# A change to a kernel

A Trainium2 kernel in raw Bass. Each change is traced through the code before it is run; then its result is given, and at the end why.

## The inputs

From the reference program:

~~~python
D_MODEL = 1024
BATCH = 1
SEQ = 256
DEPTH = 2
D_FF = 2816
NORM_EPS = 1e-6
LRU_WIDTH = 512
LRU_HEADS = 8
LRU_HEAD_DIM = LRU_WIDTH // LRU_HEADS
LRU_CONV_WIDTH = 4
LRU_C = 8.0
MLA_HEADS = 8
QK_NOPE_DIM = 64
QK_ROPE_DIM = 32
V_HEAD_DIM = 64
Q_LORA_RANK = 384
KV_LORA_RANK = 256
ROPE_THETA = 10000.0
Q_BLOCK = 128
CONV_CH = 512
CONV_WIDTH = 31
N_BRANCH = 3
IN_A = 2 * LRU_WIDTH
IN_B = Q_LORA_RANK + KV_LORA_RANK + QK_ROPE_DIM
IN_C = 2 * CONV_CH
IN_G = N_BRANCH * D_MODEL
D_IN = IN_A + IN_B + IN_C + IN_G
MAX_POS_OFFSET = 4096
HEAD_DIM = 64
FOX_HEADS = 4
NSA_HEADS = 8
NSA_KV_GROUPS = 2
DIL_HEADS = 4
MIX_WIDTH = (FOX_HEADS + NSA_HEADS + DIL_HEADS) * HEAD_DIM
DIL_PATTERNS = ((128, 1), (512, 4), (2048, 16))
ROPE_THETA_2 = 500000.0
ROPE_DIM = HEAD_DIM // 4
CMP_BLOCK = 32
CMP_STRIDE = 16
CMP_HIDDEN = 4 * HEAD_DIM
SEL_BLOCK = 64
SEL_TOPK = 16
NSA_WINDOW = 512
CONV_WIDTH_2 = 3
RMS_EPS = 1e-6
NEG_INF = -1e30
FORCE_SCORE = 1e9
N_IN = sum(IN_SPLITS)
def setup_inputs(seed=0):
    out = dict(first_inputs(seed))
    for name, value in second_inputs(seed + 1).items():
        if name != "x":
            out[name + "_2"] = value
    return out
def setup_inputs(seed=0):
    import zlib
    import numpy as np
    out = dict(_drawn_inputs(seed))
    spreads = {}
    factors = {'ffn1_norm': 3.328,
     'lru_b_gate': 32.303,
     'q_norm': 8.0,
     'kv_norm': 5.043,
     'conv_ln_g': 2.842,
     'ffn2_norm': 3.959,
     'b_nsa_gate_2': 8.0,
     'cmp_pos_k_2': 4.987,
     'conv_b_2': 4.937,
     'conv_ln_b': 5.925,
     'conv_b_out': 3.657}
    for name, (base, spread) in spreads.items():
        noise = np.random.default_rng([zlib.crc32(name.encode()), seed]).standard_normal(out[name].shape)
        drawn = base * np.exp(spread * noise) if base else spread * noise
        out[name] = __import__('jax').numpy.asarray(drawn.astype(out[name].dtype))
    for name, factor in factors.items():
        out[name] = (out[name] * factor).astype(out[name].dtype)
    return out
~~~

## The kernel

This version passes the check below. Parts that the changes do not touch are left out, as marked.

~~~python
import concourse.bass as bass
from concourse import mybir
from contextlib import ExitStack
import numpy as np
F32 = mybir.dt.float32
F32R = mybir.dt.float32r
I32 = mybir.dt.int32
ACT = mybir.ActivationFunctionType
ALU = mybir.AluOpType
AX = mybir.AxisListType
T = 256
P = 128
D = 1024
KT = D // P
DEPTH = 2
# ... lines 16 to 22 left out
FFN_AHEAD = 4
# ... lines 24 to 56 left out
CONST, NCONST = columns([("ones", P), ("ident", P), ("causal", 384), ("freq1", 1), ("phase1", 1), ("eps", 1), ("tiny", 1),
# ... lines 58 to 85 left out
FREER = dict(pb="a", pc="v", pa="a", stat_lat="a", uq="v", uk="a", uv="a", lr="a", li="a", S="v", T="a", V="v",
             A="v", C="a", B="v", O="v", stat_mu="v", stat_ln="a", stat="a", up="v", down="v") | {("pa", 0): "v", ("pa", 1): "v"}
FIXED_BANK = dict(stat_lat=7, stat_mu=7, stat_ln=7, stat=7, T=6, V=7)
class Groups:
    def __init__(self, steps, freer=FREER, fixed=FIXED_BANK):
        self.mark, self.bank, self.freer = {}, {}, {}
        marks = 0
# ... lines 93 to 98 stand in the diff
                continue
            if kind.startswith("up"):
                main, bank = i % 4, i % 4
            elif kind.startswith("down"):
                bank = 2 + i % 2
                main = 3
            elif kind == "S":
                bank = 4 + i % 2
            elif kind == "cmp":
# ... lines 108 to 124 left out
        self.marks, self.last = marks, last
class Signal:
    def __init__(self, sem, per, ahead=0):
        self.sem, self.per, self.ahead = sem, per, ahead
# ... lines 129 to 136 left out
    last = {("lr", 0): ("li", 1), ("uq", 0): ("uq", 1), ("uq", 2): ("uq", 3), ("uk", 0): ("uv", 1)}
# ... lines 138 to 142 left out
FOX_HEADS, NSA_HEADS, DIL_HEADS, HD = 4, 8, 4, 64
GROUPS = 2
ATTN_SCALE = HD ** -0.5
CMP_BLOCK, CMP_STRIDE = 32, 16
N_CMP = (T - CMP_BLOCK) // CMP_STRIDE + 1
SLOT = 16
# ... lines 149 to 151 left out
VB_COLS = 288
KC, VC, NQ, KS, KW, FQ, FK, DQ, DK, FGATE = 0, 1, 2, 6, 7, 8, 10, 12, 14, 16
F_TILES = [(2 * i, 2 * i + 1) for i in range(8)] + [(16,)]
ROTATED = {0: (KC,), 1: (2, 3), 2: (4, 5), 3: (KS, KW), 6: (12, 13), 7: (14, 15)}
HEADS2 = [(kind, i, e) for i in range(4) for e in range(2) for kind in ("sel", "win")] \
    + [(kind, i, e) for kind in ("fox", "dil") for i in range(2) for e in range(2)]
NSA_LAST = 16
LAST_OF_TILE = {n for n in range(16) if n % 4 == 3} | {n for n in range(16, 24) if n % 2}
# ... lines 160 to 185 stand in the diff
UNIT_ORDER2 = [g for g in STEPS2 if g[0] in ("f", "va", "vb", "ca", "cmp", "O")]
UNIT_BLOCKS2 = dict(f=16, va=16, vb=4 * VB_COLS // P, ca=16, cmp=16, O=16)
UNITS2 = [8 if u == ("f", 8) else UNIT_BLOCKS2[u[0]] for u in UNIT_ORDER2] + FFN_UNITS
FFN2_AT = len(UNIT_ORDER2)
UNIT_OF2 = {u: n for n, u in enumerate(UNIT_ORDER2)}
def layer_steps2():
    return (STEPS2[:2] + [("stat", 0)] + STEPS2[2:] + [("stat", 1)] + [("up0", j) for j in range(2)] + [("stat", 2)] + [("up0", j) for j in range(2, FT)]
            + [("down0", t) for t in range(KT)] + [("stat", 3)])
def used_marks2(mark):
    both = {("va", 0): ("va", 1), ("vb", 0): ("vb", 1)}
# ... lines 196 to 205 left out
LAYER2_AT = [DEPTH * len(UNITS1) + l * len(UNITS2) for l in range(DEPTH)]
def build(nc, io):
    with ExitStack() as ctx:
        def sbuf(name, shape, dt=F32, stack=ctx):
            return stack.enter_context(nc.sbuf_tensor(name, shape, dt))
# ... lines 211 to 218 left out
        scr = sbuf("scr", [P, KT, T])
# ... lines 220 to 227 left out
        ident = const[:, CONST["ident"]:CONST["ident"] + P]
# ... lines 229 to 276 left out
        with ExitStack() as phase:
# ... lines 278 to 282 left out
            h1 = sbuf("h1", [P, 4, 2 * SLOT], F32, phase)
            h_rep = sbuf("h_rep", [P, 2, 4, 2 * SLOT], F32, phase)
            k_cmp = sbuf("k_cmp", [P, 2 * SLOT], F32, phase)
            v_cmp = sbuf("v_cmp", [P, HD], F32, phase)
            v_own = sbuf("v_own", [P, NSA_HEADS, HD], F32, phase)
            h1_rows = v_own[:].rearrange("p (a h) d -> p a (h d)", a=2)
            p_cmp = sbuf("p_cmp", [P, 2 * NSA_HEADS, SLOT], F32, phase)
# ... lines 290 to 298 stand in the diff
            win_hi = sbuf("win_hi", [P, WIN], F32R, phase)
            win_lo = sbuf("win_lo", [P, WIN], F32R, phase)
            o2_hi = sbuf("o2_hi", [P, 8, T], F32R, phase)
            o2_lo = sbuf("o2_lo", [P, 8, T], F32R, phase)
            decay = sbuf("decay", [FOX_HEADS, 5, T], F32, phase)
        merged = scr
        banks = [ctx.enter_context(nc.psum_tensor(f"bank{b}", [P, 512], F32)) for b in range(8)]
# ... lines 306 to 315 left out
        class Work:
# ... lines 317 to 323 left out
            def done(self, layer, group, more=0):
                return self.done_sem(layer, self.g.mark[group] + more)
# ... lines 326 to 344 left out
            def freed_sem(self, group):
                return self.freed[self.g.freer[group][0]].sem
# ... lines 347 to 417 left out
        n2 = Norms("2", 4, 2)
# ... lines 419 to 423 left out
        rotated = signal("rotated", 6)
        win_cleared = signal("win_cleared", 1)
        win_copied = signal("win_copied", 1)
        win_made = signal("win_made", 1)
        win_hi_ready = signal("win_hi_ready", 1)
        win_split = signal("win_split", 1)
# ... lines 430 to 439 left out
        max2_ready = signal("max2_ready", len(HEADS2))
        exp2_ready = signal("exp2_ready", len(HEADS2))
        sums2_ready = signal("sums2_ready", len(HEADS2))
        probs2_ready = signal("probs2_ready", len(HEADS2))
# ... lines 444 to 452 left out
        def load_unit(sp, s, src, more=0):
# ... lines 454 to 456 left out
            sp.dma_start(raw[:, s % RAW_SLOTS, 0:n], src).then_inc(stream.raw_full[s % RAW_SLOTS].sem, 16)
        def split_hi(act, s, more=0, half=0):
# ... lines 459 to 463 left out
            act.activation(w_hi[:, s % SPLIT_SLOTS, 0:n], raw[:, s % RAW_SLOTS, 0:n], ACT.Copy).then_inc(stream.hi_ready.sem, 1)
        def split_lo(dve, s, more=0):
            n = stream.units[s] * P
            dve.wait_ge(stream.hi_ready.sem, more + (s + 1))
            dve.tensor_tensor(w_lo[:, s % SPLIT_SLOTS, 0:n], raw[:, s % RAW_SLOTS, 0:n],
                              w_hi[:, s % SPLIT_SLOTS, 0:n].bitcast(F32), ALU.subtract).then_inc(stream.lo_ready.sem, 1)
        def weights_ready(pe, s, more=0):
            pe.wait_ge(stream.lo_ready.sem, more + (s + 1))
        class Splitter:
            def __init__(self, one, units):
                self.one, self.next, self.units = one, 0, units
            def until(self, s):
                while self.next <= min(s, self.units - 1):
                    self.one(self.next)
                    self.next += 1
# ... lines 479 to 503 left out
        def by_tiles(pe, work, l, groups, tile_ready, tile_used=None, stat_after=None, stat=None):
# ... lines 505 to 525 left out
        def norm_pe(pe, work, nm, l, n, tokens=False):
            pe.wait_ge(*nm.sq_summed(l, KT * n + KT))
            pe.wait_ge(*work.bank_free(l, ("stat", n)))
# ... lines 529 to 531 left out
            pe.wait_ge(*nm.sq_ready(l, KT * n + KT))
# ... lines 533 to 538 left out
        def norm_act_root(act, work, nm, l, n, into, width=T):
            act.preload_act_table_set(LOG_EXP)
            act.wait_ge(*work.done(l, ("stat", n)))
            act.activation(into[:, 0:width], work.out(("stat", n))[:, 0:width], ACT.Ln, scale=1.0 / D, bias=eps_col)
            act.drain().then_inc(work.freed_sem(("stat", n)), 1)
            act.activation(into[:, 0:width], into[:, 0:width], ACT.Exp, scale=-0.5).then_inc(nm.std_ready.sem, 1)
# ... lines 545 to 548 left out
        def raw_high(act, nm, t, gain):
            act.activation(h_hi[:, t], x[:, t], ACT.Identity, scale=gain).then_inc(nm.h_hi_ready.sem, 1)
        def raw_low(dve, nm, l, m, t, gain):
            dve.wait_ge(*nm.h_hi_ready(l, t + (KT * m + 1)))
            dve.scalar_tensor_tensor(h_lo[:, t], x[:, t], gain, h_hi[:, t].bitcast(F32), ALU.mult,
                                     ALU.subtract).then_inc(nm.h_ready.sem, 1)
        def scale_x(pool, nm, l, std_at):
            pool.wait_ge(*nm.std_ready(l, std_at))
            for t in range(KT):
                pool.tensor_tensor(scr[:, t], x[:, t], rinv[:, 0:T], ALU.mult).then_inc(nm.x_scaled.sem, 1)
        def true_high(act, nm, l, gain, work, last_raw):
            for t in range(KT):
                act.wait_ge(*nm.x_scaled(l, t + 1))
                act.wait_ge(*(nm.raw_used(l, t + 1) if t < KT - 1 else work.done(l, last_raw)))
                act.activation(h_hi[:, t], scr[:, t], ACT.Identity, scale=gain(t)).then_inc(nm.true_hi_ready.sem, 1)
# ... lines 564 to 568 left out
        def square(act, nm, l, k, src, parity):
            act.wait_ge(*nm.sq_summed(l, k - 2))
            act.activation(sq[:, parity], src, ACT.Square).then_inc(nm.sq_ready.sem, 1)
# ... lines 572 to 583 left out
        def ffn_pe(pe, work, nm, l, w, at, n, m, hidden, raw_units):
            up, down = f"up{w}", f"down{w}"
# ... lines 586 to 633 left out
        def ffn_act(act, l, w, at, then, split):
            up, down, work = f"up{w}", f"down{w}", work1
# ... lines 636 to 663 left out
        def ffn_dve(dve, l, w, at, n, then, split):
            up, down, work = f"up{w}", f"down{w}", work1
# ... lines 666 to 708 left out
        def load_loop(sp, src, at, count, skip=0):
# ... lines 710 to 729 left out
        def softmax_dve_max(dve, work, l, g, scale, bias, probs, row, parity, signal_):
            dve.wait_ge(*work.done(l, g))
            dve.scalar_tensor_tensor(probs[:, parity, :], work.out(g)[:, 0:384], scale, bias, ALU.mult,
                                     ALU.add).then_inc(work.freed_sem(g), 1)
            dve.drain()
            dve.tensor_reduce(row[:, 8 * parity:8 * parity + 1], probs[:, parity, 0:P], AX.X, ALU.max, negate=True)
            dve.tensor_reduce(row[:, 8 * parity + 1:8 * parity + 2], probs[:, parity, P:384], AX.X, ALU.max,
                              negate=True).then_inc(signal_.sem, 1)
        def softmax_act_exp(act, probs, row, parity, ready, signal_):
            act.wait_ge(*ready)
            act.activation(probs[:, parity, 0:P], probs[:, parity, 0:P], ACT.Exp, bias=row[:, 8 * parity:8 * parity + 1],
                           accum_out=row[:, 8 * parity + 2:8 * parity + 3])
            act.activation(probs[:, parity, P:384], probs[:, parity, P:384], ACT.Exp,
                           bias=row[:, 8 * parity + 1:8 * parity + 2],
                           accum_out=row[:, 8 * parity + 3:8 * parity + 4]).then_inc(signal_.sem, 1)
        def due(i, heads):
            return ([i - 1] if i else []) + ([i] if i == heads - 1 else [])
        def softmax_dve_sums(dve, row, parity, ready, signal_, gates=None):
            dve.wait_ge(*ready)
            inv = row[:, 8 * parity + 4:8 * parity + 6]
            last = dve.reciprocal(inv, row[:, 8 * parity + 2:8 * parity + 4])
            if gates is not None:
                dve.drain()
                last = dve.tensor_tensor(inv, inv, gates, ALU.mult)
            last.then_inc(signal_.sem, 1)
        def softmax_act_norm(act, probs, row, parity, ready, signal_):
            act.wait_ge(*ready)
            act.activation(probs[:, parity, 0:P], probs[:, parity, 0:P], ACT.Identity,
                           scale=row[:, 8 * parity + 4:8 * parity + 5])
            act.activation(probs[:, parity, P:384], probs[:, parity, P:384], ACT.Identity,
                           scale=row[:, 8 * parity + 5:8 * parity + 6]).then_inc(signal_.sem, 1)
# ... lines 761 to 764 left out
        BRANCH_VEC = dict(A=0, C=16, B=8)
# ... lines 766 to 864 left out
        def mixer1_act(act, l, split):
            work, at1 = work1, LAYER1_AT[l] + MIX1_AT
            for kind, i in EVAC1:
# ... lines 868 to 877 left out
                if kind == "pb":
                    act.wait_ge(*work.done(l, g))
                    for half in range(2):
                        t, src = 2 * i + half, out[:, half * T:half * T + T]
# ... lines 882 to 908 left out
                elif kind == "pa":
# ... lines 910 to 913 left out
                    else:
                        act.wait_ge(*work.done(l, g))
                        act.activation(pad_r[:, i, LRU_TAPS - 1:], out[:, 0:T], ACT.Identity, bias=col("b_pa", i))
                        act.activation(gelu[:, i], out[:, T:2 * T], ACT.Gelu_apprx_tanh,
                                       bias=col("b_pa", 4 + i)).then_inc(work.freed_sem(g), 1)
# ... lines 919 to 931 left out
                elif kind in ("lr", "li"):
                    act.wait_ge(*work.done(l, g))
                    into, bias = (r_g, "lru_br") if kind == "lr" else (i_g, "lru_bi")
# ... lines 935 to 954 left out
                elif kind == "T":
                    act.wait_ge(*work.done(l, g))
                    if i >= 2:
                        act.wait_ge(*work.done(l, ("V", i // 2 - 1)))
                    act.activation(probs_t1[:, i % 2, :], out[:, 0:384], ACT.Copy).then_inc(work.freed_sem(g), 1)
                elif kind == "V":
                    act.wait_ge(*work.done(l, g))
                    act.activation(o1_hi[:, i], out[:, 0:T], ACT.Copy).then_inc(o_hi_ready.sem, 1)
                elif kind in ("A", "B", "C"):
                    n = "ABC".index(kind) * KT + i
                    act.wait_ge(*work.done(l, g))
                    if n >= 2:
                        act.wait_ge(*merge_step(l, n - 1))
                    last = act.activation(gate[:, i % 2], out[:, 0:T], ACT.Tanh, scale=0.5,
                                          bias=derived[:, BRANCH_VEC[kind] + i:BRANCH_VEC[kind] + i + 1])
                    if kind == "C":
                        act.activation(y_b[:, i % 2], out[:, T:2 * T], ACT.Identity,
                                       bias=col("b_pw", i)).then_inc(work.freed_sem(g), 1)
                        act.wait_ge(*merge_step(l, n + 1))
                        act.activation(m_hi[:, i], merged[:, i], ACT.Copy).then_inc(m_hi_ready.sem, 1)
# ... lines 975 to 977 left out
                elif kind == "stat_ln":
                    act.preload_act_table_set(LOG_EXP)
                    act.wait_ge(*work.done(l, g))
                    act.activation(std[:], out[:, 0:T], ACT.Ln, scale=1.0 / 512, bias=eps_col)
                    act.drain().then_inc(work.freed_sem(g), 1)
                    act.activation(std[:], std[:], ACT.Exp, scale=-0.5).then_inc(ln_std.sem, 1)
# ... lines 984 to 988 left out
                    act.activation(cv_hi[:], conv[:], ACT.Copy).then_inc(cv_hi_ready.sem, 1)
# ... lines 990 to 1027 left out
        def mixer1_dve(dve, l, split):
# ... lines 1029 to 1044 left out
            def low_merged(i):
                dve.wait_ge(*m_hi_ready(l, i + 1))
                dve.tensor_tensor(m_lo[:, i], merged[:, i], m_hi[:, i].bitcast(F32), ALU.subtract).then_inc(m_split.sem, 1)
# ... lines 1048 to 1050 left out
            for kind, i in EVAC1:
# ... lines 1052 to 1055 left out
                if kind == "pa":
# ... lines 1057 to 1070 left out
                    if i < RAW_UNITS1:
                        dve.wait_ge(*work.done(l, g))
                        dve.tensor_tensor(pad_r[:, i, LRU_TAPS - 1:], out[:, 0:T], rinv[:, 0:T], ALU.mult)
                        dve.tensor_tensor(gelu[:, i], out[:, T:2 * T], rinv[:, 0:T], ALU.mult).then_inc(work.freed_sem(g), 1)
# ... lines 1075 to 1086 left out
                elif kind == "pb" and i == 0:
                    dve.wait_ge(*xa_hi_ready(l, 1))
                    dve.tensor_tensor(xa_lo[:], xa[:], xa_hi[:].bitcast(F32), ALU.subtract).then_inc(xa_split.sem, 1)
                elif g == ("li", 1):
                    dve.wait_ge(*decay_ready(l, 1))
                    dve.tensor_tensor(r_g[:], ratio, r_g[:], ALU.subtract).then_inc(ratio_ready.sem, 1)
# ... lines 1093 to 1102 left out
                elif kind == "stat_lat":
# ... lines 1104 to 1111 left out
                    dve.tensor_tensor(lat_lo[:], lat[:], lat_hi[:].bitcast(F32), ALU.subtract).then_inc(lat_split.sem, 1)
                    dve.wait_ge(*ya_hi_ready(l, 1))
                    dve.tensor_tensor(ya_lo[:], xa[:], ya_hi[:].bitcast(F32), ALU.subtract).then_inc(ya_split.sem, 1)
                elif kind == "pc":
                    dve.wait_ge(*sig_ready(l, i + 1))
                    dve.scalar_tensor_tensor(glu[:, i, CONV_TAPS - 1:], out[:, 0:T], col("b_pc", i), gate[:, i % 2],
                                             ALU.add, ALU.mult).then_inc(work.freed_sem(g), 1)
# ... lines 1119 to 1124 left out
                elif kind == "uq":
# ... lines 1126 to 1132 left out
                    dve.tensor_tensor(b, view[96:128], trig1[96:128].unsqueeze(1).to_broadcast([32, 2, T]),
                                      ALU.mult).then_inc(work.freed_sem(g), 1)
# ... lines 1135 to 1139 left out
                elif kind == "S":
                    if i >= 2:
                        dve.wait_ge(*work.done(l, ("T", i - 2)))
# ... lines 1143 to 1145 left out
                elif kind == "V":
                    dve.wait_ge(*o_hi_ready(l, i + 1))
                    dve.tensor_tensor(o1_lo[:, i], out[:, 0:T], o1_hi[:, i].bitcast(F32), ALU.subtract).then_inc(work.freed_sem(g), 1)
                elif kind in ("A", "B", "C"):
                    if kind == "A":
                        convolve(TAPS_AT[kind])
                        dve.wait_ge(*gate_ready(l, i + 1))
                        dve.scalar_tensor_tensor(merged[:, i], gate[:, i % 2], 1.0, out[:, T:2 * T], ALU.add,
                                                 ALU.mult).then_inc(work.freed_sem(g), 1)
# ... lines 1155 to 1162 left out
                    else:
                        dve.wait_ge(*gate_ready(l, KT + i + 1))
                        dve.scalar_tensor_tensor(sq[:, i % 2], gate[:, i % 2], 1.0, out[:, T:2 * T], ALU.add,
                                                 ALU.mult).then_inc(work.freed_sem(g), 1)
                    dve.drain()
                    dve.tensor_tensor(merged[:, i], merged[:, i], sq[:, i % 2], ALU.add).then_inc(merge_step.sem, 1)
                    if kind == "B":
                        split.until(at1 + UNIT_OF[g] + AHEAD)
                        convolve(TAPS_AT[kind] if i < MU_AFTER - 1 else 4 * CONV_TAPS)
                        if i == KT - 1:
                            dve.wait_ge(*cv_hi_ready(l, 1))
                            dve.tensor_tensor(cv_lo[:], conv[:], cv_hi[:].bitcast(F32), ALU.subtract).then_inc(cv_split.sem, 1)
# ... lines 1175 to 1178 left out
                elif kind == "stat_mu":
                    dve.wait_ge(*work.done(l, g))
                    dve.tensor_scalar(std[:], out[:, 0:T], 1.0 / 512, None, ALU.mult).then_inc(work.freed_sem(g), 1)
                    dve.drain()
                    dve.tensor_tensor(conv[:], conv[:], std[:].unsqueeze(1).to_broadcast([P, 4, T]),
                                      ALU.subtract).then_inc(centred.sem, 1)
# ... lines 1185 to 1188 left out
                elif kind == "O":
                    dve.wait_ge(*work.done(l, g))
# ... lines 1191 to 1193 left out
                    dve.drain().then_inc(work.freed_sem(g), 1)
# ... lines 1195 to 1202 left out
        def c2(name, n=0, rows=slice(0, P), width=1):
            return const2[rows, CONST2[name] + n:CONST2[name] + n + width]
        def v2(name, n=0, rows=slice(0, P), width=1):
            return vec[rows, bass.ds(n + VEC2[name], width)]
        def head2(n):
            kind, i, e = HEADS2[n]
            rows = slice(64 * e, 64 * e + 64)
            if kind in ("sel", "win"):
                keys, at = (KS, 0) if kind == "sel" else (KW, GROUPS * HD)
                head = i + 4 * e
                values = [v2b[:, m, at + e * HD:at + (e + 1) * HD] for m in range(2)]
                return rows, NQ + i, keys, values, causal, gates2[:, :, 3 * head + (1 if kind == "sel" else 2)]
            head = 2 * i + e
            q, k, at, bias = (FQ, FK, 0, fox_bias[:, head]) if kind == "fox" else (DQ, DK, 256, c2("dil", width=384))
            return rows, q + i, k + i, [v2a[:, m, at + head * HD:at + (head + 1) * HD] for m in range(2)], bias, None
        qk_rot = sq[:].rearrange("p a t -> p (a t)")
        def mixer2_pe(pe, l):
            work, at2 = work2, LAYER2_AT[l]
            work.wait_banks_free(pe, l, [("f", 1), ("f", 2)])
            weights_ready(pe, at2 + 1)
            first_products(pe, n2, work, l, 0, [(("f", i + 1), at2 + i) for i in range(2)], lambda: None)
# ... lines 1224 to 1229 stand in the diff
                from_psum = {"R": [("f", i)], "SC": [("c2", 0)], "ct": [("cmp", 1)], "S": [("f", 5)] if i == 16 else [], "V": [("T", i)],
                             "W": [("T", i)], "J": [("TC", 0)]}.get(kind, [])
                work.wait_banks_free(pe, l, [("O", n) for n in range(4)] if g == ("K", 0) else [g] if opens else [], from_psum)
                if g == ("K", 0):
                    weights_ready(pe, at2 + UNIT_OF2["O", 3])
                if g in UNIT_OF2 and kind != "O":
                    s = at2 + UNIT_OF2[g]
                    weights_ready(pe, s)
                if kind == "f":
                    for half, t in enumerate(F_TILES[i]):
# ... lines 1240 to 1252 left out
                elif kind in ("ca", "cmp"):
                    pe.wait_ge(*win_split(l, 1))
# ... lines 1255 to 1271 left out
                elif kind == "SC":
                    pe.wait_ge(*rotated(l, 3))
# ... lines 1274 to 1282 left out
                elif kind == "cum":
                    pe.wait_ge(*decay_summed(l, 1))
                    for half in range(2):
                        last = pe.matmul(out[:, half * T:half * T + T], c2("pick", P * (2 * i + half), slice(0, FOX_HEADS), P),
                                         decay[:, 3], start=True, stop=True)
                elif kind == "S":
                    rows, q, k, _, _, _ = head2(i)
                    need = {0: 3, 20: 6}.get(i)
                    if need:
                        pe.wait_ge(*rotated(l, need))
                    out = work.out(g)
                    pe.matmul(out[:, 0:P], feat[rows, q, 0:P], feat[rows, k, 0:P], start=True, stop=True)
                    last = pe.matmul(out[:, P:3 * P], feat[rows, q, P:2 * P], feat[rows, k], start=True, stop=True)
# ... lines 1296 to 1302 stand in the diff
                    into = out[64 * e:64 * e + 64, 0:T]
                    more = what == "win"
                    pe.matmul(into, values[0], probs_t2[:, i % 2, 0:T], start=not more, stop=False, skip_group_check=more)
                    last = pe.matmul(into[:, P:T], values[1], probs_t2[:, i % 2, T:T + P], start=False, stop=True,
                                     skip_group_check=more)
                elif kind == "J":
# ... lines 1309 to 1311 left out
                elif kind in ("K", "O"):
                    if kind == "K" or i == 0:
                        pe.wait_ge(*o2_split(l, O_NEEDS[i if kind == "K" else KT - 1]))
# ... lines 1315 to 1325 left out
        def tile_of(n):
            kind, i, _ = HEADS2[n]
            return O2_TILE[kind] + i
        SPLIT_AT = {("J", 0): 1, ("J", 1): 2, ("W", 17): 3, ("W", 19): 4, ("W", 21): 5, ("W", 23): 6}
        def win_views(tile, par, e):
            v = feat[64 * e:64 * e + 64, tile].rearrange("p (n j a) -> p a j n", j=8, a=2)
            return v[:, par, :, 0:N_CMP], v[:, par, :, 1:N_CMP + 1]
        def mixer2_act(act, l, split):
            work, at2 = work2, LAYER2_AT[l]
# ... lines 1335 to 1361 stand in the diff
                    act.activation(v2b[:, i], out[:, 0:VB_COLS], ACT.Identity,
                                   scale=rinv[:, T + i:T + i + 1]).then_inc(work.freed_sem(g), 1)
                    if i == 1:
                        act.wait_ge(*gate_sums(l, 1))
                        act.activation(gates2[:], gates2[:], ACT.Sigmoid).then_inc(gates_ready.sem, 1)
                elif kind == "cmp":
                    act.activation(h1_rows[:, i], out[:, 0:2 * P], ACT.Gelu_apprx_tanh).then_inc(work.freed_sem(g), 1)
                elif kind == "ct":
                    act.activation(h1[:], out.rearrange("p (a c) -> p a c", a=4)[:, :, 0:2 * SLOT], ACT.Copy).then_inc(work.freed_sem(g), 1)
                elif kind == "c2":
                    act.activation(v_cmp[:], out[:, P:P + HD], ACT.Copy)
                    act.activation(k_cmp[0:64, 0:SLOT], out[0:64, 0:SLOT], ACT.Copy)
                    act.activation(k_cmp[64:P, SLOT:2 * SLOT], out[64:P, 0:SLOT], ACT.Copy).then_inc(work.freed_sem(g), 1)
                elif kind == "SC":
                    act.wait_ge(*cmp_shifted(l, 1))
                    act.activation(p_cmp[:], p_cmp[:], ACT.Exp).then_inc(cmp_exp.sem, 1)
# ... lines 1378 to 1386 stand in the diff
                    act.activation(probs_t2[:, i % 2, :], out[:, 0:384], ACT.Copy).then_inc(work.freed_sem(g), 1)
                elif kind == "W" and i < NSA_LAST:
                    act.activation(scr[:, HEADS2[i][1]], out[:, 0:T], ACT.Copy).then_inc(work.freed_sem(g), 1)
                elif kind == "W":
                    act.activation(o2_hi[:, tile_of(i)], out[:, 0:T], ACT.Copy).then_inc(o2_hi_ready.sem, 1)
                elif kind == "J":
                    act.wait_ge(*joined(l, i + 1))
# ... lines 1394 to 1403 stand in the diff
                dve.wait_ge(*forget_exp(l, 1))
                yield from log1p_steps(dve, decay[:, 2], decay[:, 4], decay[:, 1], decay[:, 3])
                dve.scalar_tensor_tensor(decay[:, 1], decay[:, 0], 0.0, decay[:, 4], ALU.min, ALU.subtract)
                dve.memset(decay[:, 2], 0.0)
# ... lines 1408 to 1410 left out
            forget = forget_steps()
            dve.memset(k_cmp[:], 0.0)
            dve.memset(win[:], 0.0).then_inc(win_cleared.sem, 1)
            dve.wait_ge(*n2.std_ready(l, 1))
# ... lines 1415 to 1424 stand in the diff
                if kind == "R":
                    tiles = ROTATED[i]
                    n, width = len(tiles), len(tiles) * T
                    part = feat[:, tiles[0]:tiles[0] + n]
# ... lines 1429 to 1431 left out
                    dve.wait_ge(*work.done(l, g))
                    dve.tensor_tensor(rot, out[:, 0:width].rearrange("p (a t) -> p a t", t=T), wide(sin2), ALU.mult).then_inc(work.freed_sem(g), 1)
                    dve.tensor_tensor(part, part, wide(cos2), ALU.mult)
                    dve.drain()
                    dve.tensor_tensor(part, part, rot, ALU.add).then_inc(rotated.sem, 1)
                elif g == ("f", 8):
                    dve.wait_ge(*work.done(l, g))
                    dve.tensor_tensor(decay[:, 0], out[0:FOX_HEADS, 0:T], rinv[0:FOX_HEADS, 0:T],
                                      ALU.mult).then_inc(work.freed_sem(g), 1)
                    dve.drain()
                    dve.tensor_scalar(decay[:, 0], decay[:, 0], v2("b_forget", rows=slice(0, FOX_HEADS)), None, ALU.add)
                    dve.drain()
# ... lines 1444 to 1457 stand in the diff
                    dve.tensor_tensor(gates2[:], v2b[:, :, 256:280], bias, ALU.add).then_inc(gate_sums.sem, 1)
                elif kind == "ct":
                    dve.wait_ge(*work.taken(l, g))
                    for t in range(2):
                        last = dve.tensor_copy(h_rep[:, t], h1[:, 2 + t].unsqueeze(1).to_broadcast([P, 4, 2 * SLOT]))
                    last.then_inc(rep_ready.sem, 1)
                elif kind == "c2":
                    dve.wait_ge(*work.taken(l, g))
                    dve.tensor_tensor(v_own[:], v_cmp[:].unsqueeze(1).to_broadcast([P, NSA_HEADS, HD]),
                                      c2("own", width=NSA_HEADS).unsqueeze(2).to_broadcast([P, NSA_HEADS, HD]),
                                      ALU.mult).then_inc(own_ready.sem, 1)
                elif kind == "SC":
                    dve.wait_ge(*work.done(l, g))
                    per_q = lambda ap, q: ap[:, 8 * q:8 * q + 8]
                    mask = lambda name, q: c2(name, SLOT * q, width=SLOT).unsqueeze(1).to_broadcast([P, NSA_HEADS, SLOT])
                    src = out[:, 0:2 * NSA_HEADS * SLOT].rearrange("p (h n) -> p h n", n=SLOT)
# ... lines 1474 to 1476 left out
                    last.then_inc(work.freed_sem(g), 1)
# ... lines 1478 to 1480 left out
                    dve.tensor_tensor(p_cmp[:], p_cmp[:], spread(0), ALU.subtract).then_inc(cmp_shifted.sem, 1)
# ... lines 1482 to 1498 left out
                elif kind == "cum":
                    dve.wait_ge(*work.done(l, g))
                    for half in range(2):
                        h = 2 * i + half
                        c = out[:, half * T:half * T + T]
                        dve.tensor_tensor(fox_bias[:, h, 0:P], causal[:, 0:P], c[:, 0:P], ALU.subtract)
                        last = dve.tensor_tensor(fox_bias[:, h, P:384], causal[:, P:384], c, ALU.subtract)
# ... lines 1506 to 1526 stand in the diff
                    dve.wait_ge(*work.done(l, g))
                    dve.tensor_tensor(pair, pair, halves(out[:, :]), ALU.add).then_inc(work.freed_sem(g), 1)
                    dve.drain().then_inc(joined.sem, 1)
                    dve.wait_ge(*o2_hi_ready(l, SPLIT_AT[g]))
                    dve.tensor_tensor(o2_lo[:, 2 + 2 * i:4 + 2 * i], pair, o2_hi[:, 2 + 2 * i:4 + 2 * i].bitcast(F32),
                                      ALU.subtract).then_inc(o2_split.sem, 1)
        def post_norm_dve(dve, l, n, m):
            dve.wait_ge(*n2.std_ready(l, n + 1))
            pair = lambda ap, t: ap[:, t:t + 2]
            for t in range(0, KT + 2, 2):
                if t < KT:
                    dve.tensor_tensor(pair(scr, t), pair(scr, t), std[:].unsqueeze(1).to_broadcast([P, 2, T]), ALU.mult)
                if t:
                    dve.tensor_tensor(pair(x, t - 2), pair(x, t - 2), pair(scr, t - 2), ALU.add).then_inc(x_new.sem, 2)
# ... lines 1541 to 1548 left out
        def ffn2_act(act, l, split):
            up, down, work, at = "up0", "down0", work2, LAYER2_AT[l] + FFN2_AT
            wcol = lambda j, half, tap: v2("conv_w", j + tap * 2 * FT + half * FT)
            bcol = lambda j, half: v2("conv_b", j + half * FT)
            def high_part(j, more):
                act.wait_ge(*hid2_made(l, more + (j + 1)))
                act.activation(hid_hi[:, more + j], hid[:, j % 2], ACT.Copy).then_inc(hid2_hi_ready.sem, 1)
            def gated(j, more, split_next):
                parity, raw_ = j % 2, j < RAW_UNITS2
                src = scaled[:, parity] if raw_ else banks[j % 4]
# ... lines 1559 to 1561 left out
                act.wait_ge(*(work.taken(l, (up, j)) if raw_ else work.done(l, (up, min(j, 4)), more + max(j - 4, 0))))
                act.activation(silu, src[:, 0:T], ACT.Identity, scale=wcol(more + j, 0, 2), bias=bcol(more + j, 0))
                act.activation(conv2[:, parity], src[:, T:2 * T], ACT.Identity, scale=wcol(more + j, 1, 2),
                               bias=bcol(more + j, 1)).then_inc(last_tap_ready.sem, 1)
# ... lines 1566 to 1568 left out
                act.wait_ge(*(raw_taps_ready(l, j + 1) if raw_ else work.taken(l, (up, 0), more + j)))
# ... lines 1570 to 1580 left out
            def output(t, more):
                act.wait_ge(*work.done(l, (down, 0), more * 2 + 2 * t))
                square(act, n2, l, more + (KT * 3 + t + 1), banks[2 + t % 2][:, 0:T], t % 2)
                act.activation(scr[:, more + t], banks[2 + t % 2][:, 0:T], ACT.Identity,
                               scale=v2("norm3", more + t)).then_inc(work.freed["a"].sem, 1)
# ... lines 1586 to 1595 left out
        def ffn2_dve(dve, l, split):
            up, work, at = "up0", work2, LAYER2_AT[l] + FFN2_AT
            wcol = lambda j, half, tap: v2("conv_w", j + tap * 2 * FT + half * FT)
            def low_part(j, more):
                dve.wait_ge(*hid2_hi_ready(l, more + (j + 1)))
                dve.tensor_tensor(hid_lo[:, more + j], hid[:, j % 2], hid_hi[:, more + j].bitcast(F32),
                                  ALU.subtract).then_inc(hid2_ready.sem, 1)
            def gated(j, more, split_next):
                out, parity, silu = banks[j % 4], j % 2, gate_half(j)
                if j < RAW_UNITS2:
                    dve.wait_ge(*work.done(l, (up, j)))
# ... lines 1607 to 1638 left out
        def rotary(e, table, pos, whole, part, freq, phase, done):
# ... lines 1640 to 1654 left out
            e.tensor_scalar(table, table, -3.1415925, None, ALU.max).then_inc(done.sem, 1)
# ... lines 1656 to 1666 left out
        def _(sp):
# ... lines 1668 to 1684 left out
            for l in range(DEPTH):
                for s in range(FFN2_AT):
                    load_unit(sp, LAYER2_AT[l] + s, packed(io["w2"], UNITS2, s, l)[0])
                    if s == 3:
                        if l == 0:
                            sp.wait_ge(*work1.done(DEPTH - 1, ("down1", KT - 1)))
# ... lines 1691 to 1715 left out
        def _(act):
# ... lines 1717 to 1741 left out
            act.wait_ge(*turned2(0, 2))
            act.activation(cos2[:], cos2[:], ACT.Sin)
            act.activation(sin2[:], sin2[:], ACT.Sin).then_inc(trig2_ready.sem, 1)
            for l in range(DEPTH):
                raw_of_new(act, l, 0)
# ... lines 1747 to 1755 stand in the diff
                ffn2_act(act, l, split)
                act.drain().then_inc(vec2_free.sem, 1)
                norm_act_root(act, work2, n2, l, 3, std)
        @block.vector
        def _(dve):
            split = Splitter(lambda s: split_lo(dve, s), len(ALL_UNITS))
            for s in (work1.done_sem, work1.freed["v"], work1.freed["a"], n1.sq_summed, vec_free,
                      work2.done_sem, work2.freed["v"], work2.freed["a"], n2.sq_summed, vec2_free):
# ... lines 1764 to 1783 left out
            for l in range(DEPTH):
                for t in range(KT):
                    raw_low(dve, n2, l, 0, t, gain2(l, 0, t))
                if l == 0:
                    dve.wait_ge(*trig2_ready(0, 1))
# ... lines 1789 to 1798 stand in the diff
                post_norm_dve(dve, l, 3, 1)
        @block.gpsimd
        def _(pool):
            pool.wait_ge(consts_in.sem, 16)
            sum_squares(pool, n1, 0, 1)
            pool.wait_ge(pos_in.sem, 32)
            pool.tensor_copy(scr[:, 1], pos_i)
# ... lines 1806 to 1834 left out
        for half in range(2):
# ... lines 1836 to 1860 left out
    for kind, n in UNIT_ORDER1:
# ... lines 1862 to 1873 left out
        elif kind in branches:
# ... lines 1875 to 1905 left out
    freq, phase = np.zeros((P, 1)), np.zeros((P, 1))
# ... lines 1907 to 1922 left out
def mixer2_units(i, l):
# ... lines 1924 to 1929 left out
    va = np.concatenate([w["fv"], w["dv"]], axis=1)
    vb = pad(np.concatenate([w["vs"], w["vw"], w["ng"]], axis=1), VB_COLS)
# ... lines 1932 to 1935 left out
    for kind, n in UNIT_ORDER2:
        if kind == "f":
            out.append(tiles_of(tiles, F_TILES[n]))
        elif kind in ("va", "vb"):
            out.append(unit(tile_blocks((va if kind == "va" else vb)[512 * n:512 * n + 512])))
        elif kind in ("ca", "cmp"):
# ... lines 1942 to 2003 left out
~~~

## The check

Each version is built for the chip and then run in the instruction-level simulator with its race detector on. The run must end, and the outputs must be finite and agree with the reference within bounds. A version can fail by a data race, a semaphore race, a deadlock, NaN or inf, wrong values, a read of memory that it has not written, or a refusal by the build. The simulator fills memory that was never written with NaN and refuses most reads of bytes that still belong to an earlier tile.

## Change 1, to the kernel above

~~~diff
--- before.py
+++ after.py
@@ -93,6 +93,8 @@
         self.freed_until, main, last, self.before = {"a": 0, "v": 0}, 0, {}, {}
         for kind, i in steps:
             g = (kind, i)
+            if kind in NOT_ON_PE:
+                continue
             if kind == "K":
                 marks += 1
                 self.mark[g] = marks
@@ -160,26 +162,29 @@
 O2_TILE = dict(fox=0, sel=2, win=2, dil=6)
 O_ORDER = [2, 3, 4, 5, 0, 1, 6, 7]
 O_NEEDS = [1, 1, 2, 2, 3, 4, 5, 6]
-MIX2_FIRST = [("f", 1), ("f", 2), ("f", 3), ("R", 1), ("f", 0), ("R", 3), ("R", 2), ("vb", 0), ("vb", 1)]
-MIX2_BESIDE = {0: [("R", 0)], 1: [("f", 8)], 3: [("va", 0)], 4: [("va", 1)], 5: [("ca", 0), ("cmp", 0)], 6: [("f", 4)],
-               7: [("ca", 1), ("cmp", 1)], 8: [("f", 5), ("ct", 0)], 9: [("c2", 0)], 10: [("SC", 0), ("f", 6)], 11: [("cum", 0)],
-               12: [("TC", 0), ("f", 7)], 13: [("cum", 1), ("R", 6)], 14: [("R", 7), ("J", 0)], 16: [("K", 0)], 17: [("K", 1)],
-               19: [("J", 1)], 20: [("K", 2)], 22: [("K", 3)], 24: [("K", 4)], 26: [("K", 5)]}
+MIX2_FIRST = [("f", 1), ("f", 2), ("f", 3), ("vb", 0), ("vb", 1), ("R", 1), ("f", 0), ("R", 3), ("R", 2), ("R", 0)]
+MIX2_BESIDE = {0: [("f", 8)], 1: [("win", 0), ("va", 0)], 2: [("win", 1), ("va", 1)], 3: [("win", 2), ("f", 4)], 4: [("win", 3)],
+               5: [("win", 4), ("f", 5)], 7: [("ca", 0), ("cmp", 0)], 8: [("ca", 1), ("cmp", 1)], 9: [("ct", 0)],
+               10: [("f", 6), ("c2", 0)], 11: [("cum", 0)], 12: [("SC", 0), ("f", 7)], 13: [("cum", 1), ("R", 6)],
+               14: [("R", 7), ("TC", 0)], 16: [("J", 0)], 17: [("K", 0)], 18: [("K", 1)], 20: [("J", 1)], 21: [("K", 2)], 23: [("K", 3)],
+               25: [("K", 4)], 27: [("K", 5)]}
+NOT_ON_PE = ("win",)
+PROBS2 = 4
 def second_steps():
     s = list(MIX2_FIRST)
     values = lambda n: ("W" if n in LAST_OF_TILE else "V", n)
-    for n in range(len(HEADS2) + 3):
+    for n in range(len(HEADS2) + 4):
         if n < len(HEADS2):
             s.append(("S", n))
-        if 0 <= n - 2 < len(HEADS2):
-            s.append(("T", n - 2))
-        if n - 3 >= 0:
-            s.append(values(n - 3))
+        if 0 <= n - 3 < len(HEADS2):
+            s.append(("T", n - 3))
+        if n - 4 >= 0:
+            s.append(values(n - 4))
         s += MIX2_BESIDE.get(n, [])
     return s + [("O", i) for i in range(4)]
 STEPS2 = second_steps()
 FREER2 = dict(f="v", R="v", va="a", vb="a", ca=None, cmp="a", ct="a", c2="a", SC="v", TC="a", cum="v", S="v", T="a", V=None, W="v",
-              J="v", O="a", stat="a", up="v", down="a") | {("W", n): "a" for n in range(NSA_LAST)}
+              J="v", O="v", stat="a", up="v", down="a") | {("W", n): "a" for n in range(NSA_LAST)}
 FIXED_BANK2 = dict(stat=7, T=6, V=7, W=7, J=6) | {("O", i): i for i in range(4)}
 WIN = 2 * 512 + 96
 O2_UNITS = [(0, 1), (2, 3), (4, 5), (6, 7)]
@@ -290,9 +295,9 @@
             p_cmp_t = sbuf("p_cmp_t", [P, T], F32, phase)
             row_cmp = sbuf("row_cmp", [P, 2, 2 * NSA_HEADS], F32, phase)
             fox_bias = sbuf("fox_bias", [P, FOX_HEADS, 384], F32, phase)
-            probs2 = sbuf("probs2", [P, 3, 384], F32, phase)
-            probs_t2 = sbuf("probs_t2", [P, 2, 384], F32, phase)
-            row2 = sbuf("row2", [P, 24], F32, phase)
+            probs2 = sbuf("probs2", [P, PROBS2, 384], F32, phase)
+            probs_t2 = scr[:, 4:7].rearrange("p a t -> p (a t)").rearrange("p (b c) -> p b c", b=2)
+            row2 = sbuf("row2", [P, 8 * PROBS2], F32, phase)
         with ExitStack() as phase:
             feat = sbuf("feat", [P, 17, T], F32, phase)
             win = sbuf("win", [P, WIN], F32, phase)
@@ -1224,6 +1229,8 @@
             norm_pe(pe, work, n2, l, 0, tokens=True)
             pe.wait_ge(consts2_in.sem, 16)
             for kind, i in STEPS2[2:]:
+                if kind in NOT_ON_PE:
+                    continue
                 g = (kind, i)
                 out = work.out(g)
                 opens = kind not in ("V", "W", "cmp", "K", "O") or (kind in ("V", "W") and HEADS2[i][2] == 0 and HEADS2[i][0] != "win")
@@ -1296,7 +1303,7 @@
                 elif kind == "T":
                     pe.wait_ge(*probs2_ready(l, i + 1))
                     for b in range(3):
-                        last = pe.transpose(out[:, b * P:(b + 1) * P], probs2[:, i % 3, b * P:(b + 1) * P], ident)
+                        last = pe.transpose(out[:, b * P:(b + 1) * P], probs2[:, i % PROBS2, b * P:(b + 1) * P], ident)
                 elif kind in ("V", "W"):
                     what, _, e = HEADS2[i]
                     values = head2(i)[3]
@@ -1335,27 +1342,29 @@
             for kind, i in STEPS2:
                 g = (kind, i)
                 out = work.out(g)
-                if g in UNIT_OF2:
+                if g in UNIT_OF2 and kind != "O":
                     split.until(at2 + UNIT_OF2[g] + AHEAD)
                 if g == ("K", 0):
                     split.until(at2 + UNIT_OF2["O", 3])
                 if kind in ("va", "vb", "cmp", "ct", "c2", "TC", "T", "W", "O"):
                     act.wait_ge(*work.done(l, g))
-                if g == ("R", 0):
-                    act.wait_ge(*win_cleared(l, 1))
-                    act.wait_ge(*rotated(l, 4))
-                    for which, tile in enumerate((KC, VC)):
-                        for par in range(2):
-                            for e in range(GROUPS):
-                                for upper, src in enumerate(win_views(tile, par, e)):
-                                    dst = win[64 * par:64 * par + 64, 512 * which:512 * which + 512].rearrange("p (j c) -> p j c", c=32)
-                                    last = act.activation(dst[:, 8 * upper:8 * upper + 8, SLOT * e:SLOT * e + N_CMP], src, ACT.Copy)
-                    last.then_inc(win_copied.sem, 1)
+                if kind == "win" and i < 4:
+                    which, par = i // 2, i % 2
+                    if i == 0:
+                        act.wait_ge(*win_cleared(l, 1))
+                        act.wait_ge(*rotated(l, 4))
+                    for e in range(GROUPS):
+                        for upper, src in enumerate(win_views((KC, VC)[which], par, e)):
+                            dst = win[64 * par:64 * par + 64, 512 * which:512 * which + 512].rearrange("p (j c) -> p j c", c=32)
+                            last = act.activation(dst[:, 8 * upper:8 * upper + 8, SLOT * e:SLOT * e + N_CMP], src, ACT.Copy)
+                    if i == 3:
+                        last.then_inc(win_copied.sem, 1)
+                elif g == ("win", 4):
+                    act.wait_ge(*win_made(l, 1))
+                    act.activation(win_hi[:], win[:], ACT.Copy).then_inc(win_hi_ready.sem, 1)
                 elif kind == "va":
                     act.activation(v2a[:, i], out[:, :], ACT.Identity, scale=rinv[:, T + i:T + i + 1]).then_inc(work.freed_sem(g), 1)
                     if i == 0:
-                        act.wait_ge(*win_made(l, 1))
-                        act.activation(win_hi[:], win[:], ACT.Copy).then_inc(win_hi_ready.sem, 1)
                         act.wait_ge(*forget_abs(l, 1))
                         act.activation(decay[:, 2], decay[:, 1], ACT.Exp, scale=-1.0).then_inc(forget_exp.sem, 1)
                 elif kind == "vb":
@@ -1378,9 +1387,9 @@
                 elif kind == "TC":
                     act.activation(p_cmp_t[:], out[:, 0:T], ACT.Copy).then_inc(work.freed_sem(g), 1)
                 elif kind == "S":
-                    softmax_act_exp(act, probs2, row2, i % 3, max2_ready(l, i + 1), exp2_ready)
+                    softmax_act_exp(act, probs2, row2, i % PROBS2, max2_ready(l, i + 1), exp2_ready)
                     for n in due(i, len(HEADS2)):
-                        softmax_act_norm(act, probs2, row2, n % 3, sums2_ready(l, n + 1), probs2_ready)
+                        softmax_act_norm(act, probs2, row2, n % PROBS2, sums2_ready(l, n + 1), probs2_ready)
                 elif kind == "T":
                     if i >= 2:
                         act.wait_ge(*work.done(l, ("W" if i - 2 in LAST_OF_TILE else "V", i - 2)))
@@ -1394,10 +1403,9 @@
                     act.activation(o2_hi[:, 2 + 2 * i:4 + 2 * i], scr[:, 2 * i:2 * i + 2], ACT.Copy).then_inc(o2_hi_ready.sem, 1)
                 elif kind == "O":
                     for half, t in enumerate(O2_UNITS[i]):
-                        src = out[:, half * T:half * T + T]
-                        square(act, n2, l, KT + t + 1, src, t % 2)
-                        last = act.activation(scr[:, t], src, ACT.Identity, scale=v2("norm1", t))
-                    last.then_inc(work.freed_sem(g), 1)
+                        square(act, n2, l, KT + t + 1, out[:, half * T:half * T + T], t % 2)
+                    if i in (0, 3):
+                        split.until(at2 + FFN2_AT + (0 if i == 0 else 1))
         def mixer2_dve(dve, l, split):
             work, at2 = work2, LAYER2_AT[l]
             def forget_steps():
@@ -1415,10 +1423,13 @@
             for kind, i in STEPS2:
                 g = (kind, i)
                 out = work.out(g)
-                if g in UNIT_OF2:
+                if g in UNIT_OF2 and kind != "O":
                     split.until(at2 + UNIT_OF2[g] + AHEAD)
                 if g == ("K", 0):
                     split.until(at2 + UNIT_OF2["O", 3])
+                if g == ("S", 6):
+                    dve.wait_ge(*win_hi_ready(l, 1))
+                    dve.tensor_tensor(win_lo[:], win[:], win_hi[:].bitcast(F32), ALU.subtract).then_inc(win_split.sem, 1)
                 if kind == "f" and i < 8:
                     dve.wait_ge(*work.done(l, g))
                     dve.tensor_tensor(feat[:, 2 * i:2 * i + 2], halves(out[:, :]), by_r(2), ALU.mult).then_inc(work.freed_sem(g), 1)
@@ -1444,14 +1455,12 @@
                     dve.tensor_scalar(decay[:, 1], decay[:, 0], -1.0, None, ALU.mult)
                     dve.drain()
                     dve.tensor_tensor(decay[:, 1], decay[:, 1], decay[:, 0], ALU.max).then_inc(forget_abs.sem, 1)
+                elif g == ("win", 4):
                     dve.wait_ge(*win_copied(l, 1))
                     for which, name in enumerate(("pos_k", "pos_v")):
                         w = win[:, 512 * which:512 * which + 512].rearrange("p (j c) -> p j c", c=32)
                         last = dve.tensor_tensor(w, w, v2(name, width=16).unsqueeze(2).to_broadcast([P, 16, 32]), ALU.add)
                     last.then_inc(win_made.sem, 1)
-                elif g == ("va", 0):
-                    dve.wait_ge(*win_hi_ready(l, 1))
-                    dve.tensor_tensor(win_lo[:], win[:], win_hi[:].bitcast(F32), ALU.subtract).then_inc(win_split.sem, 1)
                 elif g == ("vb", 1):
                     dve.wait_ge(*work.taken(l, g))
                     bias = v2("b_nsa", width=24).unsqueeze(1).to_broadcast([P, 2, 24])
@@ -1506,21 +1515,30 @@
                     last.then_inc(work.freed_sem(g), 1)
                 elif kind == "S":
                     bias, gate_ = head2(i)[4:]
-                    if i >= 3:
-                        dve.wait_ge(*work.done(l, ("T", i - 3)))
-                    softmax_dve_max(dve, work, l, g, ATTN_SCALE, bias, probs2, row2, i % 3, max2_ready)
+                    if i >= PROBS2:
+                        dve.wait_ge(*work.done(l, ("T", i - PROBS2)))
+                    softmax_dve_max(dve, work, l, g, ATTN_SCALE, bias, probs2, row2, i % PROBS2, max2_ready)
                     if 5 <= i <= 10:
                         for _ in range(3):
                             next(forget, None)
                     if i == 1:
                         dve.wait_ge(*gates_ready(l, 1))
                     for n in due(i, len(HEADS2)):
-                        softmax_dve_sums(dve, row2, n % 3, exp2_ready(l, n + 1), sums2_ready, head2(n)[5])
+                        softmax_dve_sums(dve, row2, n % PROBS2, exp2_ready(l, n + 1), sums2_ready, head2(n)[5])
                 elif kind == "W" and i >= NSA_LAST:
                     dve.wait_ge(*o2_hi_ready(l, SPLIT_AT[g]))
                     dve.tensor_tensor(o2_lo[:, tile_of(i)], out[:, 0:T], o2_hi[:, tile_of(i)].bitcast(F32),
                                       ALU.subtract).then_inc(work.freed_sem(g), 1)
                     dve.drain().then_inc(o2_split.sem, 1)
+                elif kind == "O":
+                    for half, t in enumerate(O2_UNITS[i]):
+                        dve.wait_ge(*n2.sq_ready(l, KT + O2_UNITS[i][1] + 1))
+                        last = dve.tensor_scalar(scr[:, t], out[:, half * T:half * T + T], v2("norm1", t), None, ALU.mult)
+                    last.then_inc(work.freed_sem(g), 1)
+                    if i == 3:
+                        dve.drain()
+                    if i in (0, 3):
+                        split.until(at2 + FFN2_AT + (0 if i == 0 else 1))
                 elif kind == "J":
                     pair = scr[:, 2 * i:2 * i + 2]
                     dve.wait_ge(*work.taken(l, ("W", 8 * i + 7)))
@@ -1747,9 +1765,9 @@
                 norm_act_root(act, work2, n2, l, 0, rinv, T + 2)
                 act.wait_ge(*vec2_full(l, 16))
                 mixer2_act(act, l, split)
-                split.until(LAYER2_AT[l] + FFN2_AT + FFN_AHEAD - 1)
                 norm_act_root(act, work2, n2, l, 1, std)
                 raw_of_new(act, l, 1)
+                split.until(LAYER2_AT[l] + FFN2_AT + FFN_AHEAD - 1)
                 norm_act_root(act, work2, n2, l, 2, rinv)
                 true_high(act, n2, l, lambda t: gain2(l, 1, t), work2, ("up0", RAW_UNITS2 - 1))
                 act.preload_act_table_set(SILU)
@@ -1789,10 +1807,10 @@
                     dve.wait_ge(consts2_in.sem, 16)
                 dve.wait_ge(*vec2_full(l, 16))
                 mixer2_dve(dve, l, split)
-                split.until(LAYER2_AT[l] + FFN2_AT + FFN_AHEAD - 1)
                 post_norm_dve(dve, l, 1, 0)
                 for t in range(KT):
                     raw_low(dve, n2, l, 1, t, gain2(l, 1, t))
+                split.until(LAYER2_AT[l] + FFN2_AT + FFN_AHEAD - 1)
                 true_low(dve, n2, l, lambda t: gain2(l, 1, t))
                 ffn2_dve(dve, l, split)
                 dve.drain().then_inc(vec2_free.sem, 1)
~~~

### Trace

1. The diff, hunk by hunk.
 - `Groups` skips kinds in `NOT_ON_PE`, so ("win", i) gets no mark or bank.
 - The schedule is reordered: vb goes before R 1, R 0 goes into the prologue, and there are five `win` steps. `PROBS2 = 4`, T lags S by 3, V/W lags by 4, and O is freed by "v".
 - `probs2` has 4 slots, `row2` 32 columns, and `probs_t2` becomes a view of `scr[:, 4:7]`.
 - PE skips `win` and indexes `probs2` modulo 4.
 - ACT: window copies are split over win 0..3, `win_hi` goes to win 4, softmax slots are modulo 4, and O does only `square` plus two FFN splits.
 - DVE: the position add is at win 4 and `win_lo` at S 6. Slots are modulo 4, and O writes `scr`.
 - ACT and DVE move `split.until(... FFN_AHEAD - 1)` after the raw work.

2. Does a `win` step break the builder? ACT and DVE call `out = work.out(g)` before the kind test, and win has no bank. The body of `out` is left out. In `Groups`, K takes a mark and then reaches `continue`, also without a visible bank, and the loops call `work.out` for K. The printed lines therefore give no refusal. Where `Groups` is first instantiated, relative to `NOT_ON_PE`, is also left out.

3. Is `probs_t2` the right shape? `scr[:, 4:7]` is 3 × 256 = 768 columns, F32, and 2 × 384 = 768. SBUF per partition: `probs2` +1536 B, `row2` +32 B, `probs_t2` −3072 B. The total shrinks.

4. Who else touches scr tiles 4..6 between T 0 and W 23? W n < 16 writes `scr[:, HEADS2[i][1]]`, tiles 0..3; J uses `2 * i:2 * i + 2`, tiles 0..3. O writes all eight tiles, after W 23 on PE, and its write is behind `sq_ready`, which is behind ACT's `work.done` for O. PE matmuls complete in order by the Trainium skill's TensorE page, so W 23 has read slot 1 by then. The last earlier reader of scr in the second layer, `post_norm_dve` of the previous layer, is on DVE ahead of S 0. ACT's T 0 waits for PE T 0, which waits `probs2_ready`, which needs DVE's S 0 maximum. That chain orders the reuse. Rewriting a slot inside the loop waits for V or W i−2. Closed.

5. The four-slot pipeline. Step n on PE: S n, T n−3, V n−4.
 - n = 4: S 4 needs bank 4, freed by DVE's maximum of S 2. DVE waits T 0 before writing slot 0. T 0 was issued on PE at n = 3 and waits `probs2_ready` 1, given by ACT's norm at S 1.
 - n = 14: DVE waits T 10, issued at n = 13.
 - n = 27: T 24 does not exist and W 23 runs. `due(23)` returns 22 and 23, so `probs2_ready` reaches 24.
 Row offsets reach 8·3 + 5 = 29 of 32. No wait points forward.

6. Rotation counts. The order R 1, R 3, R 2, R 0, R 6, R 7 gives 1..6. S 0 waits 3: tiles 2..5, 6 and 7 are done. win 0 waits 4: KC is rotated, and VC was written by f 0 earlier on DVE. S 20 waits 6, and R 7 stands after S 14. f 4 and f 5 are at steps 3 and 5, before S 16. Each count matches its need.

7. The window chain. ACT copies at steps 1..4 and win 3 raises `win_copied`. Could an earlier part be unfinished at that increment? ACT is strict FIFO by the Trainium skill's PSUM page, and the former block also raised once after sixteen copies. DVE's win 4 at step 5 waits `win_copied`, adds and raises `win_made`; ACT's win 4 waits it and raises `win_hi_ready`; DVE takes it just before S 6, and PE needs `win_split` only at ca 0, after S 7. At step 5 ACT reaches win 4 after S 5, T 2, V 1, none needing DVE's S 6. There is no cycle.
 The old f 8 path also lost its `win_copied` wait. f 8 now ends with `forget_abs`, ACT's va 0 waits that and raises `forget_exp`, and the generator waits for it at S 5. va 0 is at step 1. Closed.

8. vb before R 1: is `rinv` ready for `scale=rinv[:, T + i:...]`? ACT itself writes `rinv` with the Exp in `norm_act_root`. Formerly done(vb 0) also followed R 1, hence DVE's use of `rinv`; that link is gone. `mixer2_dve` waits `n2.std_ready(l, 1)` before its splits, so a low part made there, and the vb product using it, follows the Exp. How many units are split earlier is left out. If unit 3 was already split, what stands on ACT itself is the `vec2_full` wait and `split_hi` activations between Exp and vb 0, one per new unit of f 2, f 3, vb 0. A residual doubt stays.
 `gates_ready` is awaited at DVE S 1, and ACT raises it at vb 1 after `gate_sums`; both precede.

9. O evacuation. ACT squares both halves of bank i, then DVE waits `sq_ready` for KT + `O2_UNITS[i][1]` + 1: KT+2, KT+4, KT+6, KT+8. So both ACT reads of the bank finish before DVE reads it, and no two engines share it. DVE reads PSUM and writes SBUF with a pointer scalar, which is legal. The free is raised by DVE, matching `O="v"`, in step order after the J and W frees. The final `drain` comes before `post_norm_dve` reads scr. The vector `vec` stays held until DVE's own `vec2_free`.

10. K and J. J 0 is after W 7 (step 11) and J 1 after W 15 (step 19, J 1 at 20). K 0, K 1 need one split, K 2, K 3 two (21, 23), K 4 three (W 17 at step 21, K 4 at 25), K 5 four (W 19 at 23, K 5 at 27). Main-bank users end at R 7/TC 0, step 14, so the four O banks can be claimed at step 17. J 0 needs TC 0, issued earlier. SC at 12 follows c2 at 10.

11. Splits. The O steps are excluded from the ordinary lookahead; `("K", 0)` still splits through O 3. O 0 then asks for FFN unit 0 and O 3 for unit 1, on both ACT and DVE. All four O units are live at K 0, so at least four split slots exist and unit 0 replaces at newest O 0, which is done by then. Units 2 and 3 come after `raw_low`. PE runs up 0 and up 1 before stat 2, and ACT's split stands before its stat 2 root, so PE can finish. FREER and the unit order share `UNIT_ORDER2`, with f 1, f 2 still first, matching `first_products`. No cycle appears.

12. Weighing. No printed line yields a certain fault. The riskiest new access is ACT's T writing `scr[:, 4:7]`; the chain through `max2_ready` and `probs2_ready`, and O's `sq_ready` wait, close it. The doubts left are the `rinv` order on ACT and hidden lines that might use scr or the win bank. The forecast is a pass.

Verdict before the run: it passes the check (chance of passing: 73 in 100).

### Result

The version passed the check.

## Why change 1 passed

A near version failed with a data race:

~~~text
RaceCondition: Single-core race (core 0)
READ(scr) without proper synchronization with prior op WRITE(scr) which is DVE instruction #1434, but this READ is only synchronized with DVE instructions through #1433.
Prior Instruction I-17037 : DVE TensorScalarPtr wait:S[sq_ready_2]>=10 out=[dt.float32@scr_set:[[2048, 128], [1, 256]]] in=[dt.float32@bank0_set:[[512, 128], [1, 256]], dt.float32@vec_set:[[505, 128], [1, 1]]] op0=AluOpType.mult reverse0=False op1=AluOpType.bypass reverse1=False apply_transpose=False is_tensor_scalar_addr=False is_scalar_tensor_tensor=False is_tensor_tensor_scan=False negate_second_output=False 
[cut]
~~~

From that version to this one:

~~~diff
--- before.py
+++ after.py
@@ -1536,4 +1536,6 @@
                         last = dve.tensor_scalar(scr[:, t], out[:, half * T:half * T + T], v2("norm1", t), None, ALU.mult)
                     last.then_inc(work.freed_sem(g), 1)
+                    if i == 3:
+                        dve.drain()
                     if i in (0, 3):
                         split.until(at2 + FFN2_AT + (0 if i == 0 else 1))
~~~

The delicate place is the move of O's evacuation from ACT to DVE. Now `dve.tensor_scalar(scr[:, t], ..., v2("norm1", t), ...)` writes `scr`, and the next DVE consumer, `post_norm_dve`, reads `scr` on the same engine. That reader waits only `n2.std_ready`, which the stat 1 chain raises through ACT's squares and the PE; nothing in that chain waits for DVE's `scr` writes. `last.then_inc(work.freed_sem(g), 1)` signals them, but no printed line makes DVE wait on that count before the read. Before the change ACT wrote `scr` and its later Ln/Exp led to `std_ready`.

The line that keeps it right is `if i == 3:` / `dve.drain()`, after the last O step and before `post_norm_dve`.

The near version lacks exactly these two lines. Its message names the prior write as a DVE TensorScalarPtr waiting `S[sq_ready_2]>=10`, from bank0 into `scr`, that is, an O 0 write (8 + 1 + 1 = 10), with the read ordered only through DVE #1433 while the write is #1434. The reader is cut off; likely it is the `pair(scr, t)` multiply in `post_norm_dve`. The rule is in the Trainium skill's VectorE page: queue order on DVE does not by itself make a same-engine read after write safe. The page measured stale reads between two consecutive DVE operations and says that one operation in between removes them; the race detector refuses this read although further O writes stand in between.

On a chip. No chip run of this version is shown, and a pass in the simulator leaves that open.

The trace in hindsight. The forecast was right. Step 9 decided it: "The final `drain` comes before `post_norm_dve` reads scr" is the closing line, though stated without the reason that the `std_ready` wait does not cover DVE's own writes. Its counts KT+2, KT+4, KT+6, KT+8 recount as 10, 12, 14, 16, and the message shows 10.

Step 12 is false in ranking: "The riskiest new access is ACT's T writing `scr[:, 4:7]`"; the near run shows it is DVE's O write to `scr` read back by DVE. Step 11 is false where it says "FREER and the unit order share `UNIT_ORDER2`": `FREER2` is a table by kind that does not use that list; the printed loop that shares it is the packing loop `for kind, n in UNIT_ORDER2:`, and the forecast does not change.

The pass settles, for the simulator, the `rinv` doubt of step 8 and the unseen `scr` and bank users of step 12. Steps 2, 8, 11 and 12 rested partly on left-out lines.

To carry over. When a change moves the writes of a buffer onto the engine that later reads it, check for a drain or a wait on those writes between the two, since a semaphore raised by another engine's parallel chain does not cover them.
